# A change to a kernel

A Trainium2 kernel in raw Bass. Each change is traced through the code before it is run; then its result is given, and at the end why.

## The inputs

From the reference program:

~~~python
D_MODEL = 1024
BATCH = 1
SEQ = 512
DEPTH = 4
N_MIXERS = 3
HEAD_DIM = 64
N_HEADS = D_MODEL // HEAD_DIM
Q_BLOCK = 128
NSA_KV_GROUPS = 4
NSA_CMP_LEN = 32
NSA_CMP_STRIDE = 16
NSA_CMP_HIDDEN = 256
NSA_SEL_LEN = 64
NSA_TOP_N = 16
NSA_WINDOW = 512
NSA_IN_DIM = N_HEADS * HEAD_DIM + 6 * NSA_KV_GROUPS * HEAD_DIM + 3 * N_HEADS
SB_IN_DIM = 3 * N_HEADS * HEAD_DIM
SWA_KV_HEADS = 2
SWA_WINDOW = 128
SWA_IN_DIM = (N_HEADS + 2 * SWA_KV_HEADS) * HEAD_DIM
D_FF = 2816
CONV_WIDTH = 3
RMS_EPS = 1e-6
NEG_INF = -1e30
SEL_FORCE = 1e4
N_NSA_LAYERS = (DEPTH + 2) // 3
N_SB_LAYERS = (DEPTH + 1) // 3
N_SWA_LAYERS = DEPTH // 3
kernel_name = "hybrid_nsa_stickbreak_swasink_convffn"
_drawn_inputs = setup_inputs
def setup_inputs(seed: int = 0) -> dict:
    key = jax.random.key(seed)
    ks = jax.random.split(key, 20)
    f32 = jnp.float32
    hd = N_HEADS * HEAD_DIM
    def nrm(k, shape, fan_in):
        return jax.random.normal(k, shape, f32) * fan_in ** -0.5
    return {
        'x': jax.random.normal(ks[0], (BATCH, SEQ, D_MODEL), f32),
        'norm_g': 1.0 + 0.1 * jax.random.normal(ks[1], (DEPTH, 4, D_MODEL), f32),
        'nsa_w_in': nrm(ks[2], (N_NSA_LAYERS, D_MODEL, NSA_IN_DIM), D_MODEL),
        'nsa_cmp_pos': 0.1 * jax.random.normal(ks[3], (N_NSA_LAYERS, 2, NSA_CMP_LEN, HEAD_DIM), f32),
        'nsa_cmp_w1': nrm(ks[4], (N_NSA_LAYERS, 2, NSA_CMP_LEN * HEAD_DIM, NSA_CMP_HIDDEN), NSA_CMP_LEN * HEAD_DIM),
        'nsa_cmp_w2': nrm(ks[5], (N_NSA_LAYERS, 2, NSA_CMP_HIDDEN, HEAD_DIM), NSA_CMP_HIDDEN),
        'nsa_w_out': nrm(ks[6], (N_NSA_LAYERS, hd, D_MODEL), hd),
        'sb_w_in': nrm(ks[7], (N_SB_LAYERS, D_MODEL, SB_IN_DIM), D_MODEL),
        'sb_w_out': nrm(ks[8], (N_SB_LAYERS, hd, D_MODEL), hd),
        'swa_w_in': nrm(ks[9], (N_SWA_LAYERS, D_MODEL, SWA_IN_DIM), D_MODEL),
        'swa_sinks': 0.5 * jax.random.normal(ks[10], (N_SWA_LAYERS, N_HEADS), f32),
        'swa_w_out': nrm(ks[11], (N_SWA_LAYERS, hd, D_MODEL), hd),
        'ffn_w_up': nrm(ks[12], (DEPTH, D_MODEL, 2 * D_FF), D_MODEL),
        'ffn_conv_w': nrm(ks[13], (DEPTH, CONV_WIDTH, 2 * D_FF), CONV_WIDTH),
        'ffn_conv_b': 0.02 * jax.random.normal(ks[14], (DEPTH, 2 * D_FF), f32),
        'ffn_w_down': nrm(ks[15], (DEPTH, D_FF, D_MODEL), D_FF),
    }
def setup_inputs(seed=0):
    import zlib
    import numpy as np
    out = dict(_drawn_inputs(seed))
    spreads = {}
    factors = {}
    for name, (base, spread) in spreads.items():
        noise = np.random.default_rng([zlib.crc32(name.encode()), seed]).standard_normal(out[name].shape)
        drawn = base * np.exp(spread * noise) if base else spread * noise
        out[name] = jnp.asarray(drawn.astype(out[name].dtype))
    for name, factor in factors.items():
        out[name] = (out[name] * factor).astype(out[name].dtype)
    return out
~~~

## The kernel

This version passes the check below. Parts that the changes do not touch are left out, as marked.

~~~python
from contextlib import ExitStack
import numpy as np
import concourse.bass as bass
from concourse import mybir
F32 = mybir.dt.float32
F32R = mybir.dt.float32r
ALU = mybir.AluOpType
ACT = mybir.ActivationFunctionType
AX_X = mybir.AxisListType.X
P = 128
D = 1024
T = 512
DC = D // P
TC = T // P
DEPTH = 4
# ... lines 16 to 20 left out
DFF = 2816
FC = DFF // P
# ... lines 23 to 29 left out
RING = 4
AHEAD = 3
UP_PANELS = FC // 2
# ... lines 33 to 41 left out
MIX_UNITS = {"nsa": 28, "sb": 24, "swa": 10}
class Marks:
    def __init__(self, sem, start=0):
        self.sem, self.n, self.off, self.first = sem, start, None, start
# ... lines 46 to 50 left out
        self.off, self.first, self.per = i * per, self.n, per
# ... lines 52 to 59 left out
        self.kinds = kinds
        self.mix_u, self.out_u, self.up_u, self.down_u = [], [], [], []
        self.mix_p, self.out_p, self.up_p, self.down_p = [], [], [], []
# ... lines 63 to 79 left out
def hybrid_layers(nc, ins, out, kinds=KIND):
    plan = Plan(kinds)
    base0 = (nc.sbuf_base + 63) // 64 * 64
    with ExitStack() as ctx:
        def sem(name):
            return ctx.enter_context(nc.semaphore(name))
        K = 1024
        A_ = 96 * K
        T_ = 184 * K
# ... lines 89 to 99 left out
        xh = fixed("xh", [P, DC, T], F32R)
        xl = fixed("xl", [P, DC, T], F32R)
        w_raw = fixed("w_raw", [P, RING, 1024], F32)
        w_hi = fixed("w_hi", [P, RING, 1024], F32R)
        w_lo = fixed("w_lo", [P, RING, 1024], F32R)
        small = Space(T_, 208 * K - 128)
        ones = small("ones", [P, P], F32)
        norm_g = small("norm_g", [P, DEPTH * 4, DC], F32)
# ... lines 108 to 118 left out
        sq = norm_t("sq", [P, 4, T], F32)
        ss = norm_t("ss", [P, T], F32)
        rn = norm_t("rn", [P, T], F32)
        dh = norm_t("dh", [P, 2, T], F32)
# ... lines 123 to 125 left out
        mix_u = Space(A_, T_)("mix_u", [P, DC, T], F32)
        ffn_u = Space(16 * K, 32 * K)("ffn_u", [P, DC, T], F32)
        psum = ctx.enter_context(nc.psum_tensor("psum", [P, 8, 512], F32))
        consts_landed = sem("consts_landed")
        conv_landed = sem("conv_landed")
        x_landed = [sem(f"x_landed{k}") for k in range(DC // 2)]
        raw_landed = [sem(f"raw_landed{k}") for k in range(RING)]
        hi_done = sem("hi_done")
        split_done = sem("split_done")
        bank_done = sem("bank_done")
        units_done = sem("units_done")
# ... lines 137 to 142 left out
        sq_done = sem("sq_done")
        ss_done = sem("ss_done")
        ssum_done = sem("ssum_done")
        r_done = sem("r_done")
        u_done = sem("u_done")
        dh_done = sem("dh_done")
        h_done = sem("h_done")
        xh_done = sem("xh_done")
        x_ready = sem("x_ready")
        sqh_done = sem("sqh_done")
        ssh_done = sem("ssh_done")
        rsum_done = sem("rsum_done")
        rsum_read = sem("rsum_read")
# ... lines 156 to 170 left out
        def panel_free(pe, p, i=None, step=0):
            if p >= 2:
                pe.wait_ge(evac_v, at(i, step, v_after[p - 1]))
                if s_after[p - 1]:
                    pe.wait_ge(evac_s, s_after[p - 1])
        def bank(p, o):
            return psum[:, 4 * (p % 2) + o, :]
        def load_unit(sp, src, u, i=None):
            if u >= RING or i is not None:
                sp.wait_ge(split_done, at(i, 4, u - RING + 1))
            sp.dma_start(w_raw[:, u % RING, :], src).then_inc(raw_landed[u % RING], 16)
        def load_units(sp, w, first, u0, count, done=0):
# ... lines 183 to 192 left out
        def split_hi(act, u, i=None):
            if u >= plan.units:
                return
            act.wait_ge(raw_landed[u % RING], at(i, 16, 16 * (u // RING + 1)))
            if u >= RING or i is not None:
                act.wait_ge(units_done, at(i, 4, u - RING + 1))
            nc.scalar.activation(w_hi[:, u % RING, :], w_raw[:, u % RING, :], ACT.Copy).then_inc(hi_done, 1)
        def split_lo(dve, u, i=None):
            if u >= plan.units:
                return
            dve.wait_ge(hi_done, at(i, 4, u + 1))
            nc.vector.tensor_tensor(w_lo[:, u % RING, :], w_raw[:, u % RING, :],
                                    w_hi[:, u % RING, :].bitcast(F32), ALU.subtract).then_inc(split_done, 1)
        def split_his(act, u, count):
            count = min(count, plan.units - AHEAD - u)
            turns = count // 4 if count >= 8 else 0
            if turns:
                with act.Fori(0, turns) as i:
                    for k in range(4):
                        split_hi(act, u + k + AHEAD, i)
            for k in range(4 * turns, count):
                split_hi(act, u + k + AHEAD)
        def split_los(dve, u, count):
            count = min(count, plan.units - AHEAD - u)
            turns = count // 4 if count >= 8 else 0
            if turns:
                with dve.Fori(0, turns) as i:
                    for k in range(4):
# ... lines 221 to 241 stand in the diff
                    before(j)
                pe.wait_ge(ready or x_ready, 8 * n + 2 * j + 2)
# ... lines 244 to 250 stand in the diff
            mm = nc.tensor.matmul(bank(p, 3), ones[:], ss[:], start=True, stop=True)
            if by_token:
                for t in range(TC):
                    mm = nc.tensor.matmul(bank(p, 2)[:, t:t + 1], ss[:, t * P:(t + 1) * P], ones[:, 0:1],
                                          start=(t == 0), stop=(t == TC - 1), skip_group_check=True)
            mm.then_inc(rsum_done, 1)
        def act_rb(act, ch, n, p, by_token):
            act.wait_ge(rsum_done, n + 1)
            if by_token:
                act.wait_ge(s_chain, ch.then(nc.scalar.activation(rt[:], bank(p, 2)[:, 0:TC], ACT.Ln, bias=eps[:], scale=1.0 / D)))
                nc.scalar.activation(rt[:], rt[:], ACT.Exp, scale=-0.5)
            a = nc.scalar.activation(rb[:], bank(p, 3), ACT.Ln, bias=eps[:], scale=1.0 / D)
# ... lines 263 to 282 stand in the diff
                    dve.wait_ge(bank_done, 6 * s + 3 * half + o + 1)
                else:
                    dve.wait_ge(units_done, u_end)
                nc.vector.tensor_copy(u[:, 4 * half + o, :], bank(p, o)).then_inc(u_done, 1)
            dve.wait_ge(u_done, 8 * s + 4 * half + 4)
            dve.sem_inc(evac_v, 1)
        def pool_sum_squares(pool, ch, s):
            pool.wait_ge(sq_done, 8 * s + 2)
            m = ch.then(nc.gpsimd.tensor_tensor(ss[:], sq[:, 0, :], sq[:, 1, :], ALU.add))
            pool.wait_ge(sq_done, 8 * s + 3)
            pool.wait_ge(g_chain, m)
            m = ch.then(nc.gpsimd.tensor_tensor(ss[:], ss[:], sq[:, 2, :], ALU.add))
            pool.wait_ge(sq_done, 8 * s + 4)
            pool.wait_ge(g_chain, m)
            nc.gpsimd.tensor_tensor(ss[:], ss[:], sq[:, 3, :], ALU.add).then_inc(ss_done, 1)
        def act_rn(act, ch, s, p):
            act.wait_ge(ssum_done, s + 1)
# ... lines 300 to 344 stand in the diff
            for c in range(2, DC):
                pool.wait_ge(sqh_done, 8 * (s + 1) + c + 1)
                pool.wait_ge(ssh_done, 8 * (s + 1) + c)
# ... lines 348 to 375 stand in the diff
            col = at(i, 4, 2 * p)
            if 0 in steps:
                if i is None or p == 0:
                    act.wait_ge(conv_landed, 32 * (l + 1))
                for q in (0, 1, 2, 3):
                    o = (0, 2, 1, 3)[q]
                    cc = col + (q // 2) + FC * (q % 2)
                    act.wait_ge(xo_done, n4 + (q + 1))
                    nc.scalar.activation(cv[:, o, :], xo[:, o, 2:T + 2], ACT.Identity, bias=conv_b[:, bass.ds(cc, 1)],
                                         scale=conv_w[:, 2, bass.ds(cc, 1)]).then_inc(tap_done, 1)
# ... lines 386 to 389 left out
            if 2 in steps:
                for a in range(2):
                    act.wait_ge(prod_done, n2 + (a + 1))
                    nc.scalar.activation(ah[:, bass.ds(col + a, 1), :], cv[:, 2 + a, :], ACT.Copy).then_inc(ah_done, 1)
        def dve_ffn_panel(dve, ch, l, p, i, steps):
# ... lines 395 to 398 left out
            if 0 in steps:
                dve.wait_ge(units_done, at(i, 8, plan.up_u[l] + 4 * (p + 1)))
                if l or p:
                    dve.wait_ge(conv_done, n4)
                for q in range(4):
# ... lines 404 to 406 left out
                    nc.vector.tensor_tensor(xo[:, o, 2:T + 2], bank(pp, o), rb[:], ALU.mult).then_inc(xo_done, 1)
                dve.wait_ge(xo_done, n4 + 4)
                dve.sem_inc(evac_v, 1)
            for a in range(2):
                if 1 + a in steps:
# ... lines 412 to 417 left out
                    for o, m in zip((a, 2 + a), marks):
                        cc = col + (a + FC * (o // 2))
                        dve.wait_ge(v_chain, m)
                        nc.vector.scalar_tensor_tensor(
                            cv[:, o, :], xo[:, o, 0:T], conv_w[:, 0, bass.ds(cc, 1)], cv[:, o, :], ALU.mult, ALU.add).then_inc(conv_done, 1)
            if 3 in steps:
                for a in range(2):
                    dve.wait_ge(ah_done, n2 + (a + 1))
                    nc.vector.tensor_tensor(al[:, bass.ds(col + a, 1), :], cv[:, 2 + a, :],
                                            ah[:, bass.ds(col + a, 1), :].bitcast(F32), ALU.subtract).then_inc(a_ready, 1)
        def pool_ffn(pool, l):
            with pool.Fori(0, UP_PANELS) as i:
                for a in range(2):
                    pool.wait_ge(silu_done, i * 2 + (2 * UP_PANELS * l + a + 1))
                    pool.wait_ge(conv_done, i * 4 + (4 * UP_PANELS * l + 2 * a + 2))
# ... lines 433 to 439 stand in the diff
            with act.Fori(0, (UP_PANELS - 1) // 2) as i:
                for k in range(2):
                    for j in range(4):
                        c = u0 + 4 * (k + 1) + j + AHEAD
                        split_hi8(act, c, i)
                        act_ffn_panel(act, l, k, i, ((0,), (), (1,), (2,))[j])
            act_ffn_panel(act, l, UP_PANELS - 1, None, (0, 1, 2))
# ... lines 447 to 455 stand in the diff
            nc.scalar.activation(w_hi[:, u % RING, :], w_raw[:, u % RING, :], ACT.Copy).then_inc(hi_done, 1)
        def split_lo8(dve, u, i):
            dve.wait_ge(hi_done, i * 8 + (u + 1))
            nc.vector.tensor_tensor(w_lo[:, u % RING, :], w_raw[:, u % RING, :],
# ... lines 460 to 466 stand in the diff
            z.then_inc(zeros_set, 1)
            dve.wait_ge(zeros_set, l + 1)
            with dve.Fori(0, (UP_PANELS - 1) // 2) as i:
                ch.enter(i, 8)
                for k in range(2):
                    for j in range(4):
                        c = u0 + 4 * (k + 1) + j + AHEAD
                        split_lo8(dve, c, i)
                        dve_ffn_panel(dve, ch, l, k, i, (j,))
            ch.leave((UP_PANELS - 1) // 2)
            dve_ffn_panel(dve, ch, l, UP_PANELS - 1, None, (0, 1, 2, 3))
            d0 = plan.down_u[l]
            split_los(dve, d0, FC // 2 + 2)
# ... lines 480 to 485 stand in the diff
        slopes = tail(2048, "slopes", [P, H])
        sinks = tail(2112, "sinks", [P, H])
        mins = tail(2176, "mins", [P, 32])
# ... lines 489 to 614 left out
        o_ready = sem("o_ready")
# ... lines 616 to 625 left out
        def sp_mixer(sp, l, kind):
            u0 = plan.mix_u[l]
            j = sum(x == kind for x in kinds[:l])
            first, w = MIX_UNITS[kind], ins[kind + "_in"]
            load_units(sp, w, first * j, u0, 4, 0 if l else AHEAD)
            if l:
                sp.wait_ge(units_done, plan.mix_u[l])
# ... lines 633 to 649 left out
        def kv_panel(pe, p, us, js=range(4)):
            if 0 in js:
                panel_free(pe, p)
            for j in js:
                u = us[j]
                pe.wait_ge(split_done, u + 1)
                wh = w_hi[:, u % RING, :].rearrange("p (k c) -> p k c", k=2)
                wl = w_lo[:, u % RING, :].rearrange("p (k c) -> p k c", k=2)
# ... lines 658 to 667 left out
                mm.then_inc(units_done, 1)
        def act_k(act, l, b, c0, n_o, rep=1):
            for o in range(n_o):
                act.wait_ge(kt_done, kc_before[l] + c0 + o + 1)
                for a in range(2):
                    g = 2 * o + a
                    src = ktmp[64 * a:64 * a + 64, b, o, :].unsqueeze(1).to_broadcast([64, rep, T])
                    for e in (a, 1 - a):
                        nc.scalar.activation(kh[b][64 * e:64 * e + 64, g * rep:(g + 1) * rep, :], src, ACT.Copy).then_inc(kh_done, 1)
        def dve_k_low(dve, ch, l, b, c0, n_o, rep=1):
            for o in range(n_o):
                dve.wait_ge(kh_done, 4 * (kc_before[l] + c0 + o + 1))
# ... lines 680 to 693 left out
        def dve_q(dve, ch, l, half, p, u_end, scale, dst):
            dve.wait_ge(units_done, u_end)
# ... lines 696 to 701 left out
        def dve_k(dve, ch, l, b, p, u_end, n_o):
            dve.wait_ge(units_done, u_end)
            for o in range(n_o):
                nc.vector.tensor_tensor(ktmp[:, b, o, :], bank(p, o), rb[:], ALU.mult).then_inc(kt_done, 1)
        def act_v(act, ch, b, p, u_end):
            act.wait_ge(units_done, u_end)
# ... lines 708 to 726 left out
        def pe_attention(pe, l, kind):
# ... lines 728 to 743 left out
            def turn(it, more):
# ... lines 745 to 775 left out
        def dve_attention(dve, ch, l, kind):
# ... lines 777 to 779 left out
            def queries(it, r):
# ... lines 781 to 783 left out
                nc.vector.tensor_tensor(qs[d_, r % 2, :], qt[s_, bass.ds(it * 2 + r // 2, 1), :],
                                        qs[s_, r % 2, :].bitcast(F32), ALU.subtract).then_inc(qs_ready, 1)
            def biased(it, s):
# ... lines 787 to 797 left out
                x = nc.vector.tensor_tensor_reduce(out=sp_[:, s % 4, 0:nk * P], in0=psum[:, s % 4, 0:nk * P], in1=bias,
                                                   scale=1.0, scalar=3e38, op0=ALU.add, op1=ALU.min,
# ... lines 800 to 809 left out
            def turn(it, more):
                def output(job, steps):
# ... lines 812 to 827 left out
                    if 3 in steps:
# ... lines 829 to 832 left out
                        if kind == "nsa":
                            dve.wait_ge(oa_done, it * (n // 4) + (OM_FREE + oa0 + job - 1))
                            nc.vector.tensor_tensor(om[:, job % 2, :, :], bk, bc, ALU.mult).then_inc(om_done, 1)
                        else:
                            nc.vector.tensor_tensor(ot[:, :, bass.ds((it * R + r) * DH, DH)], bk, bc, ALU.mult).then_inc(om_done, 1)
# ... lines 838 to 876 left out
        def act_attention(act, l, kind):
# ... lines 878 to 881 left out
            def queries(it, r):
# ... lines 883 to 886 left out
                nc.scalar.activation(qs[s_, r % 2, :], qt[s_, bass.ds(it * 2 + r // 2, 1), :], ACT.Copy).then_inc(qh_done, 1)
            def turn(it, more):
# ... lines 889 to 902 left out
                def copy(s):
# ... lines 904 to 906 left out
                    nc.scalar.activation(pt[:, 1, 0:nk * P], psum[:, 5, 0:nk * P], ACT.Copy).then_inc(pts_done, 1)
# ... lines 908 to 922 left out
        def pool_attention(pool, l, kind):
# ... lines 924 to 927 left out
            def table(it, r):
# ... lines 929 to 931 left out
                nc.gpsimd.tensor_tensor(tb[:, r % 2, 0:w], dist[:, 0:w],
                                        slopes[:, bass.ds(it * R + r, 1)].to_broadcast([P, w]), ALU.mult).then_inc(tb_done, 1)
            def turn(it, more):
                def add(job):
# ... lines 936 to 941 left out
                    nc.gpsimd.tensor_tensor(dst, dst, om[:, job % 2, :, :], ALU.add).then_inc(oa_done, 1)
# ... lines 943 to 953 left out
        def pe_turn_o(pe, l, src, p, cs):
            for c in cs:
                if c >= 4:
                    pe.wait_ge(o_ready, 8 * l + c - 3)
# ... lines 958 to 960 left out
        def act_turn_o(act, l, p):
            for c in range(DC):
                act.wait_ge(ott_done, 8 * l + c + 1)
                nc.scalar.activation(xh[:, c, :], bank(p + 1, c % 4), ACT.Copy).then_inc(oh_done, 1)
        def dve_turn_o(dve, l, p):
            for c in range(DC):
                dve.wait_ge(oh_done, 8 * l + c + 1)
                nc.vector.tensor_tensor(xl[:, c, :], bank(p + 1, c % 4), xh[:, c, :].bitcast(F32), ALU.subtract).then_inc(o_ready, 1)
        def pe_out(pe, l, src):
            p, u = plan.out_p[l], plan.out_u[l]
            def turn_next(j):
                if j in (1, 2):
# ... lines 973 to 998 stand in the diff
            panel_free(pe, A)
            pe.wait_ge(gw_ready, k + 1)
            for c in range(DC):
                mm = three(bank(A, 3)[0:48, :], gwh[:, c, :], gwl[:, c, :], xh[:, c, :], xl[:, c, :], c == 0, c == DC - 1)
            mm.then_inc(gate_sum, 1)
            def hidden(j):
# ... lines 1005 to 1007 left out
                pe.wait_ge(split_done, u + 1)
                for q in range(4):
                    m, cols = 4 * (j % 4) + q, slice(CMP_HID * q, CMP_HID * (q + 1))
                    mm = three(bank(A, c)[0:NX, 0:CMP_HID], xch[c][:, m, :, :].rearrange("p g n -> p (g n)"),
                               xcl[c][:, m, :, :].rearrange("p g n -> p (g n)"), w_hi[:, u % RING, cols], w_lo[:, u % RING, cols],
                               m == 0, m == 15)
                mm.then_inc(units_done, 1)
# ... lines 1015 to 1077 left out
            pe.wait_ge(v_ready, kvs_before[l] + 2)
            pe_attention(pe, l, "nsa")
            pe.wait_ge(oa_done, OM_FREE + oa_before[l] + 2 * H)
            pe_out(pe, l, ot)
# ... lines 1082 to 1088 stand in the diff
            split_his(act, u0 + 4, 8)
            split_hi(act, u0 + 12 + AHEAD)
            for c in range(2):
                act.wait_ge(xcf_done, 2 * k + c + 1)
                nc.scalar.activation(xch[c][:], xcf[c][:], ACT.Copy).then_inc(xch_done, 1)
            split_his(act, u0 + 13, 3)
            act_k(act, l, 0, 0, 2)
            act_v(act, ch, 0, p0 + 3, u0 + 16)
            split_his(act, u0 + 16, 4)
# ... lines 1098 to 1103 left out
            act.wait_ge(units_done, u0 + 26)
# ... lines 1105 to 1111 left out
            for half in range(2):
                act.wait_ge(ca_done, 2 * k + half + 1)
                v = sp_[:, 2 * half:2 * half + 2, :]
                nc.scalar.activation(v, v, ACT.Exp, scale=-1.0).then_inc(ce_done, 1)
            act_k(act, l, 1, 2, 2)
            act_v(act, ch, 1, p0 + 5, u0 + 28)
            for i in range(TC):
                act.wait_ge(co_done, TC * k + i + 1)
                for q in range(2):
                    m = ch.then(nc.scalar.activation(ot[:, i, 512 * q:512 * q + 512], bank(p0 + 5 - i % 2, q), ACT.Copy))
                act.wait_ge(s_chain, m)
                act.sem_inc(co_ready, 1)
            act.wait_ge(k_ready, kc_before[l] + 4)
            act_attention(act, l, "nsa")
            act_turn_o(act, l, plan.out_p[l])
# ... lines 1127 to 1133 stand in the diff
            split_lo(dve, u0 + 4 + AHEAD)
            dve_q(dve, ch, l, 0, p0, u0 + 4, -SCALE, qt)
            split_los(dve, u0 + 5, 4)
            dve_q(dve, ch, l, 1, p0 + 1, u0 + 8, -SCALE, qt)
            split_los(dve, u0 + 9, 4)
            dve.wait_ge(units_done, u0 + 12)
# ... lines 1140 to 1158 left out
            for c in range(2):
                dve.wait_ge(xch_done, 2 * k + c + 1)
                nc.vector.tensor_tensor(xcl[c][:], xcf[c][:], xch[c][:].bitcast(F32), ALU.subtract).then_inc(xc_ready, 1)
# ... lines 1162 to 1166 left out
            nc.vector.tensor_tensor(glog[:], bank(p0 + 4, 3)[0:48, :], rb[0:48, :], ALU.mult).then_inc(glog_done, 1)
# ... lines 1168 to 1202 left out
            for half in range(2):
# ... lines 1204 to 1209 left out
                nc.vector.tensor_tensor(v, v, spread(0, half), ALU.subtract).then_inc(ca_done, 1)
# ... lines 1211 to 1213 left out
            for half in range(2):
                v = rows(half)
                dve.wait_ge(ce_done, 2 * k + half + 1)
                dve.wait_ge(v_chain, ch.then(nc.vector.tensor_reduce(stat(0, half), v, AX_X, ALU.add)))
                dve.wait_ge(v_chain, ch.then(nc.vector.tensor_scalar(stat(0, half), stat(0, half), 1e-30, None, ALU.max)))
                dve.wait_ge(v_chain, ch.then(nc.vector.reciprocal(stat(1, half), stat(0, half))))
                dve.wait_ge(v_chain, ch.then(nc.vector.tensor_tensor(stat(3, half), stat(1, half), stat(2, half), ALU.mult)))
                nc.vector.tensor_tensor(v, v, spread(3, half), ALU.mult).then_inc(cp_ready, 1)
# ... lines 1222 to 1233 left out
        def pool_nsa(pool, l):
# ... lines 1235 to 1238 left out
            pool.wait_ge(units_done, plan.mix_u[l] + 26)
# ... lines 1240 to 1246 left out
        def pe_swa(pe, l):
            n, u0, p0 = 2 * l, plan.mix_u[l], plan.mix_p[l]
            panel_free(pe, p0)
            for j in range(2):
                u = u0 + j
                pe.wait_ge(split_done, u + 1)
                for q in range(4):
                    c = 4 * j + q
                    if q % 2 == 0:
                        pe.wait_ge(x_ready, 8 * n + c + 2)
                    wk, wv = slice(256 * q, 256 * q + P), slice(256 * q + P, 256 * q + 2 * P)
                    three(bank(p0, 0), w_hi[:, u % RING, wk], w_lo[:, u % RING, wk], xh[:, c, :], xl[:, c, :], c == 0, c == DC - 1)
                    for t in range(TC):
                        tok = slice(t * P, (t + 1) * P)
                        mm = three(bank(p0, 2)[:, tok], xh[:, c, tok], xl[:, c, tok], w_hi[:, u % RING, wv],
# ... lines 1262 to 1269 stand in the diff
            pe.wait_ge(v_ready, kvs_before[l] + 1)
            pe_attention(pe, l, "swa")
# ... lines 1272 to 1278 stand in the diff
            for t in range(TC):
                for g in range(SG):
                    src = bank(p0, 2)[:, t * P + g * DH:t * P + (g + 1) * DH]
                    m = ch.then(nc.scalar.activation(vt[0][:, t, g * P:(g + 1) * P].rearrange("p (e d) -> p e d", d=DH),
                                                     src.unsqueeze(1).to_broadcast([P, 2, DH]), ACT.Copy, scale=rt[:, t:t + 1]))
# ... lines 1284 to 1286 left out
            split_his(act, u0 + 3, 7)
            act.wait_ge(k_ready, kc_before[l] + 1)
            act.wait_ge(q_done, qn_before[l] + 2)
            act.wait_ge(mix_landed, 16 * small_before[l])
            act_attention(act, l, "swa")
            act_turn_o(act, l, plan.out_p[l])
# ... lines 1293 to 1299 stand in the diff
            dve.wait_ge(kt_done, kc_before[l] + 1)
            dve.sem_inc(evac_v, 1)
            dve_k_low(dve, ch, l, 0, 0, 1, 2)
            split_los(dve, u0 + 3, 3)
            dve_q(dve, ch, l, 0, p0 + 1, u0 + 6, -SCALE, qt)
            split_los(dve, u0 + 6, 4)
            dve_q(dve, ch, l, 1, p0 + 2, u0 + 10, -SCALE, qt)
            dve.wait_ge(mix_landed, 16 * small_before[l])
            dve.wait_ge(v_chain, ch.then(nc.vector.tensor_scalar(neg_sinks[:], sinks[:], -1.0, None, ALU.mult)))
            dve_attention(dve, ch, l, "swa")
            dve_turn_o(dve, l, plan.out_p[l])
# ... lines 1311 to 1314 left out
            pool_attention(pool, l, "swa")
        OFF = {0: 0, 1: 512, 3: 896, 2: 1024}
        HT = 8
        def sb_banks(e):
# ... lines 1319 to 1328 stand in the diff
                for j in range(4):
                    u = u0 + 4 * k + j
                    pe.wait_ge(split_done, u + 1)
                    for q in range(2):
                        c = 2 * j + q
                        w_ = slice(512 * q, 512 * q + 512)
                        for t in range(TC):
                            tok = slice(t * P, (t + 1) * P)
                            mm = three(bank(p0 + k, t), xh[:, c, tok], xl[:, c, tok], w_hi[:, u % RING, w_], w_lo[:, u % RING, w_],
                                       c == 0, c == DC - 1)
                    mm.then_inc(units_done, 1)
            panel_free(pe, p0 + 7)
# ... lines 1341 to 1390 left out
                        scores(e + 2)
                values(HT - 1)
                pe.wait_ge(so_done, it * HT + HT)
# ... lines 1394 to 1400 stand in the diff
                act.wait_ge(units_done, u0 + 20 + 4 * half)
                for t in range(TC):
                    m = ch.then(nc.scalar.activation(sv_t[:, t, 512 * half:512 * half + 512], bank(p0 + 4 + half, t), ACT.Copy,
                                                     scale=rt[:, t:t + 1]))
# ... lines 1405 to 1407 left out
                if half == 0:
                    split_his(act, u0 + 21, 3)
            with act.Fori(0, H // HT) as it:
                ch.enter(it, 2 * HT)
                def logs(e):
# ... lines 1413 to 1417 left out
                    act.wait_ge(s_chain, ch.then(nc.scalar.activation(b, b, ACT.Exp, scale=-1.0)))
# ... lines 1419 to 1429 left out
                act.wait_ge(so_done, it * HT + HT)
            ch.leave(H // HT)
            act_turn_o(act, l, plan.out_p[l])
# ... lines 1433 to 1439 stand in the diff
                dve_q(dve, ch, l, k % 2, p0 + k, u0 + 4 * k + 4, SCALE if k < 2 else 1.0, sq_t if k < 2 else sk_t)
                for j in range(5, 8):
                    split_lo(dve, u0 + 4 * k + j + AHEAD)
            split_los(dve, u0 + 20, 4)
# ... lines 1444 to 1449 left out
            with dve.Fori(0, H // HT) as it:
                def sticks(e):
# ... lines 1452 to 1454 left out
                    nc.vector.scalar_tensor_tensor(sb_sp[:, e % 2, :], sb_banks(e), 0.0, sb_l[:, e % 2, :], ALU.max, ALU.add).then_inc(spm_done, 1)
# ... lines 1456 to 1463 left out
                    nc.vector.tensor_tensor(later[:, 2, :], part(1, 3), later[:, 0, :], ALU.add).then_inc(later_done, 1)
                def output(e):
# ... lines 1466 to 1504 left out
        def _(sp):
            sp.dma_start(norm_g[:], ins["norm_g"]).then_inc(consts_landed, 16)
            sp.dma_start(ident[:], ins["ident"]).then_inc(consts_landed, 16)
            for k in range(DC // 2):
                sp.dma_start(h[:, 2 * k:2 * k + 2, :], ins["x"][:, 2 * k:2 * k + 2, :]).then_inc(x_landed[k], 16)
                if k < AHEAD:
                    load_unit(sp, ins[kinds[0] + "_in" if kinds[0] else "w_up"][k], k)
            for l, kind in enumerate(kinds):
                if l:
                    sp.wait_ge(conv_done, 4 * UP_PANELS * l)
# ... lines 1515 to 1520 left out
            last = per * len(kinds) - 1
            for c in range(DC):
                sp.wait_ge(h_done, 8 * last + c + 1)
                sp.dma_start(out[:, c, :], h[:, c, :]).then_inc(out_landed, 16)
            sp.wait_ge(out_landed, 16 * DC)
# ... lines 1526 to 1534 left out
        def _(act):
# ... lines 1536 to 1540 left out
            for l, kind in enumerate(kinds):
                last = l == len(kinds) - 1
# ... lines 1543 to 1552 left out
        def _(dve):
# ... lines 1554 to 1556 left out
            nc.vector.memset(ones[:], 1.0).then_inc(ones_set, 1)
            dve_update(dve, -1, None, None, 0)
            for l, kind in enumerate(kinds):
                last = l == len(kinds) - 1
# ... lines 1561 to 1567 left out
        def _(pool):
# ... lines 1569 to 1571 left out
            for l, kind in enumerate(kinds):
                last = l == len(kinds) - 1
# ... lines 1574 to 1635 left out
def kernel(**inputs):
# ... lines 1637 to 1642 left out
    ins = {k: nc.dram_tensor(k, v.shape, mybir.dt.from_np(v.dtype), kind="ExternalInput").ap() for k, v in arrays.items()}
# ... lines 1644 to 1648 left out
~~~

## The check

Each version is built for the chip and then run in the instruction-level simulator with its race detector on. The run must end, and the outputs must be finite and agree with the reference within bounds. A version can fail by a data race, a semaphore race, a deadlock, NaN or inf, wrong values, a read of memory that it has not written, or a refusal by the build. The simulator fills memory that was never written with NaN and refuses most reads of bytes that still belong to an earlier tile. The race detector takes semaphore waits and drains, with what follows from them, as order. Queue order serves between TensorE's matmuls and transposes, except in the row-tile case below; on another engine it does not order a compute instruction's write after an earlier compute instruction's read, whatever the distance. It also counts as data races, when nothing orders them, two engines on one PSUM bank and 32-partition quadrant, reads included; two matmuls from different row tiles of one tiling mode into one bank and quadrant; and two Pool instructions in which different Q7 cores both read or both write the same 16 partitions, the cores being counted from each operand's start partition. A wait on an engine's compute instruction covers its earlier compute instructions. Most reads of SBUF or PSUM bytes last written under another tensor's name are refused, padding included.

## Change 1, to the kernel above

~~~diff
--- before.py
+++ after.py
@@ -221,21 +221,59 @@
                         split_lo(dve, u + k + AHEAD, i)
             for k in range(4 * turns, count):
                 split_lo(dve, u + k + AHEAD)
-        def unit_products(pe, p, u, xhi, xlo, first, last, i=None):
+        def unit_products(pe, p, u, xhi, xlo, first, last, i=None, between=None):
             pe.wait_ge(split_done, at(i, 4, u + 1))
-            unit_matmuls(p, u, xhi, xlo, first, last, last)
-        def unit_matmuls(p, u, xhi, xlo, first, last, by_bank):
+            unit_matmuls(p, u, xhi, xlo, first, last, last, between)
+        def unit_matmuls(p, u, xhi, xlo, first, last, by_bank, between=None):
             wh = w_hi[:, u % RING, :].rearrange("p (k o c) -> p k o c", k=2, c=P)
             wl = w_lo[:, u % RING, :].rearrange("p (k o c) -> p k o c", k=2, c=P)
             order = [(k, o) for o in range(4) for k in range(2)] if by_bank else [(k, o) for k in range(2) for o in range(4)]
             for k, o in order:
+                if between and k == 0:
+                    between(o)
                 nc.tensor.matmul(bank(p, o), wh[:, k, o, :], xhi(k), start=(first and k == 0), stop=False)
                 nc.tensor.matmul(bank(p, o), wl[:, k, o, :], xhi(k), start=False, stop=False)
                 mm = nc.tensor.matmul(bank(p, o), wh[:, k, o, :], xlo(k), start=False, stop=(last and k == 1))
                 if by_bank and k == 1 and o < 3:
                     mm.then_inc(bank_done, 1)
             mm.then_inc(units_done, 1)
-        def x_panel(pe, p, u0, n, i=None, step=0, turn=4, ready=None, output=False, before=None):
+        def first_panel(pe, p, u0, n):
+            panel_free(pe, p)
+            for j in range(4):
+                u = u0 + j
+                wh = w_hi[:, u % RING, :].rearrange("p (k o c) -> p k o c", k=2, c=P)
+                wl = w_lo[:, u % RING, :].rearrange("p (k o c) -> p k o c", k=2, c=P)
+                for k in range(2):
+                    c = 2 * j + k
+                    pe.wait_ge(xh_done, 8 * n + c + 1)
+                    pe.wait_ge(split_done, u + 1)
+                    for o in range(4):
+                        nc.tensor.matmul(bank(p, o), wh[:, k, o, :], xh[:, c, :], start=(c == 0), stop=False)
+                        nc.tensor.matmul(bank(p, o), wl[:, k, o, :], xh[:, c, :], start=False, stop=False)
+                    pe.wait_ge(x_ready, 8 * n + c + 1)
+                    for o in range(4):
+                        mm = nc.tensor.matmul(bank(p, o), wh[:, k, o, :], xl[:, c, :], start=False, stop=(c == DC - 1))
+                mm.then_inc(units_done, 1)
+        def after_rsum(pe, p, u0, n, by_token):
+            panel_free(pe, p)
+            def sums_taken(o):
+                if o == (2 if by_token else 3):
+                    pe.wait_ge(rsum_read, n + 1)
+            for j in range(4):
+                pe.wait_ge(split_done, u0 + j + 1)
+                unit_matmuls(p, u0 + j, lambda k: xh[:, 2 * j + k, :], lambda k: xl[:, 2 * j + k, :], j == 0, j == 3,
+                             False) if j else first_by_bank(p, u0, sums_taken)
+        def first_by_bank(p, u, before):
+            wh = w_hi[:, u % RING, :].rearrange("p (k o c) -> p k o c", k=2, c=P)
+            wl = w_lo[:, u % RING, :].rearrange("p (k o c) -> p k o c", k=2, c=P)
+            for o in range(4):
+                before(o)
+                for k in range(2):
+                    nc.tensor.matmul(bank(p, o), wh[:, k, o, :], xh[:, k, :], start=(k == 0), stop=False)
+                    nc.tensor.matmul(bank(p, o), wl[:, k, o, :], xh[:, k, :], start=False, stop=False)
+                    mm = nc.tensor.matmul(bank(p, o), wh[:, k, o, :], xl[:, k, :], start=False, stop=False)
+            mm.then_inc(units_done, 1)
+        def x_panel(pe, p, u0, n, i=None, step=0, turn=4, ready=None, output=False, before=None, between=None):
             panel_free(pe, p, i, step)
             for j in range(4):
                 if before:
@@ -244,7 +282,7 @@
                 pe_u = u0 + j
                 pe.wait_ge(split_done, at(i, turn, pe_u + 1))
                 unit_matmuls(p, pe_u, lambda k: xh[:, 2 * j + k, :], lambda k: xl[:, 2 * j + k, :], j == 0, j == 3,
-                             output and j == 3)
+                             output and j == 3, between if j == 3 else None)
         def pe_rsum(pe, n, p, by_token):
             pe.wait_ge(ssh_done, 8 * (n + 1))
             panel_free(pe, p)
@@ -263,20 +301,25 @@
             a.then_inc(rsum_read, 1)
             act.wait_ge(rsum_read, n + 1)
             nc.scalar.activation(rb[:], rb[:], ACT.Exp, scale=-0.5).then_inc(rb_done, 1)
-        def pe_post(pe, s, p):
-            panel_free(pe, p + 1)
-            pe.wait_ge(ss_done, s + 1)
-            nc.tensor.matmul(bank(p + 1, 3), ones[:], ss[:], start=True, stop=False)
-            for o in range(4):
-                pe.wait_ge(sq_done, 8 * s + 5 + o)
-                mm = nc.tensor.matmul(bank(p + 1, 3), ones[:], sq[:, o, :], start=False, stop=(o == 3))
-            mm.then_inc(ssum_done, 1)
-        def act_squares(act, s, half, u):
+        def pe_post(pe, s, p, o):
+            if o == 2:
+                panel_free(pe, p + 1)
+                pe.wait_ge(ss_done, s + 1)
+                nc.tensor.matmul(bank(p + 1, 3), ones[:], ss[:], start=True, stop=False)
+            for c in ((), (), (0,), (1,), (2, 3))[o]:
+                pe.wait_ge(sq_done, 8 * s + 5 + c)
+                mm = nc.tensor.matmul(bank(p + 1, 3), ones[:], sq[:, c, :], start=False, stop=(c == 3))
+            if o == 4:
+                mm.then_inc(ssum_done, 1)
+        def act_squares(act, s, half, p, u_end):
             if half:
                 act.wait_ge(ss_done, s + 1)
             for o in range(4):
-                act.wait_ge(u_done, 8 * s + 4 * half + o + 1)
-                nc.scalar.activation(sq[:, o, :], u[:, 4 * half + o, :], ACT.Square).then_inc(sq_done, 1)
+                if o < 3:
+                    act.wait_ge(bank_done, 6 * s + 3 * half + o + 1)
+                else:
+                    act.wait_ge(units_done, u_end)
+                nc.scalar.activation(sq[:, o, :], bank(p, o), ACT.Square).then_inc(sq_done, 1)
         def dve_take_u(dve, s, p, half, u_end, u):
             for o in range(4):
                 if o < 3:
@@ -300,45 +343,45 @@
             act.wait_ge(s_chain, ch.then(nc.scalar.activation(rn[:], bank(p + 1, 3), ACT.Ln, bias=eps[:], scale=1.0 / D)))
             nc.scalar.activation(rn[:], rn[:], ACT.Exp, scale=-0.5).then_inc(r_done, 1)
         def dve_update(dve, s, u, g_post, g_pre):
-            if u is not None:
-                dve.wait_ge(r_done, s + 1)
-            for c0 in range(0, DC, 2):
-                if u is not None:
-                    for c in (c0, c0 + 1):
-                        if c >= 2:
-                            dve.wait_ge(h_done, 8 * s + c - 1)
-                        nc.vector.scalar_tensor_tensor(dh[:, c % 2, :], u[:, c, :], norm_g[:, g_post, c:c + 1],
-                                                       rn[:], ALU.mult, ALU.mult).then_inc(dh_done, 1)
-                    for c in (c0, c0 + 1):
-                        dve.wait_ge(dh_done, 8 * s + c + 1)
-                        nc.vector.tensor_tensor(h[:, c, :], h[:, c, :], dh[:, c % 2, :], ALU.add).then_inc(h_done, 1)
-                if g_pre is not None:
-                    for c in (c0, c0 + 1):
-                        dve.wait_ge(xh_done, 8 * (s + 1) + c + 1)
-                        if s < 0:
-                            dve.wait_ge(x_landed[c // 2], 16)
-                        else:
-                            dve.wait_ge(h_done, 8 * s + c + 1)
-                        nc.vector.scalar_tensor_tensor(xl[:, c, :], h[:, c, :], norm_g[:, g_pre, c:c + 1],
-                                                       xh[:, c, :].bitcast(F32), ALU.mult, ALU.subtract).then_inc(x_ready, 1)
-                if s < 0 and c0 // 2 < AHEAD:
-                    split_lo(dve, c0 // 2)
+            def low(c):
+                dve.wait_ge(xh_done, 8 * (s + 1) + c + 1)
+                nc.vector.scalar_tensor_tensor(xl[:, c, :], h[:, c, :], norm_g[:, g_pre, c:c + 1],
+                                               xh[:, c, :].bitcast(F32), ALU.mult, ALU.subtract).then_inc(x_ready, 1)
+            if u is None:
+                for c in range(DC):
+                    dve.wait_ge(x_landed[c // 2], 16)
+                    low(c)
+                    if c % 2:
+                        split_lo(dve, c // 2)
+                return
+            dve.wait_ge(r_done, s + 1)
+            for c in range(DC):
+                if c >= 2:
+                    dve.wait_ge(h_done, 8 * s + c - 1)
+                nc.vector.scalar_tensor_tensor(dh[:, c % 2, :], u[:, c, :], norm_g[:, g_post, c:c + 1],
+                                               rn[:], ALU.mult, ALU.mult).then_inc(dh_done, 1)
+                if c and g_pre is not None:
+                    dve.wait_ge(h_done, 8 * s + c)
+                    low(c - 1)
+                dve.wait_ge(dh_done, 8 * s + c + 1)
+                nc.vector.tensor_tensor(h[:, c, :], h[:, c, :], dh[:, c % 2, :], ALU.add).then_inc(h_done, 1)
+            if g_pre is not None:
+                dve.wait_ge(h_done, 8 * s + DC)
+                low(DC - 1)
         def act_update(act, s, g_pre, first_units=False):
-            for c0 in range(0, DC, 2):
+            for c in range(DC):
                 if s < 0:
-                    act.wait_ge(x_landed[c0 // 2], 16)
-                for c in (c0, c0 + 1):
-                    if s >= 0:
-                        act.wait_ge(h_done, 8 * s + c + 1)
-                    nc.scalar.activation(xh[:, c, :], h[:, c, :], ACT.Copy, scale=norm_g[:, g_pre, c:c + 1]).then_inc(xh_done, 1)
-                for c in (c0, c0 + 1):
-                    if c >= 4:
-                        act.wait_ge(ssh_done, 8 * (s + 1) + c - 3)
-                    elif s >= 0:
-                        act.wait_ge(ssum_done, s + 1)
-                    nc.scalar.activation(sq[:, c % 4, :], h[:, c, :], ACT.Square).then_inc(sqh_done, 1)
-                if first_units and c0 // 2 < AHEAD:
-                    split_hi(act, c0 // 2)
+                    act.wait_ge(x_landed[c // 2], 16)
+                else:
+                    act.wait_ge(h_done, 8 * s + c + 1)
+                nc.scalar.activation(xh[:, c, :], h[:, c, :], ACT.Copy, scale=norm_g[:, g_pre, c:c + 1]).then_inc(xh_done, 1)
+                if c >= 4:
+                    act.wait_ge(ssh_done, 8 * (s + 1) + c - 3)
+                elif s >= 0:
+                    act.wait_ge(ssum_done, s + 1)
+                nc.scalar.activation(sq[:, c % 4, :], h[:, c, :], ACT.Square).then_inc(sqh_done, 1)
+                if first_units and c % 2:
+                    split_hi(act, c // 2)
         def pool_h_squares(pool, s):
             pool.wait_ge(sqh_done, 8 * (s + 1) + 2)
             nc.gpsimd.tensor_tensor(ss[:], sq[:, 0, :], sq[:, 1, :], ALU.add).then_inc(ssh_done, 2)
@@ -348,28 +391,31 @@
                 nc.gpsimd.tensor_tensor(ss[:], ss[:], sq[:, c % 4, :], ALU.add).then_inc(ssh_done, 1)
         def pe_ffn(pe, l, n):
             u0, p0 = plan.up_u[l], plan.up_p[l]
-            x_panel(pe, p0, u0, n)
+            first_panel(pe, p0, u0, n)
             pe_rsum(pe, n, p0 + 1, False)
-            pe.wait_ge(rsum_read, n + 1)
-            with pe.Fori(0, (UP_PANELS - 1) // 2) as i:
+            after_rsum(pe, p0 + 1, u0 + 4, n, False)
+            x_panel(pe, p0 + 2, u0 + 8, n)
+            with pe.Fori(0, (UP_PANELS - 3) // 2) as i:
                 for k in range(2):
-                    x_panel(pe, p0 + 1 + k, u0 + 4 + 4 * k, n, i, 2, 8)
+                    x_panel(pe, p0 + 3 + k, u0 + 12 + 4 * k, n, i, 2, 8)
             for half in range(2):
                 d0, p = plan.down_u[l] + FC // 2 * half, plan.down_p[l] + half
+                s = 2 * l + 1 if kinds[0] else l
                 panel_free(pe, p)
                 turns = (FC // 2 - 2) // 4
                 def down_unit(k, i=None):
                     pe.wait_ge(a_ready, at(i, 8, FC * l + 2 * k + 2))
                     off = (lambda q: 2 * k + q) if i is None else (lambda q: 8 * i + (2 * k + q))
                     unit_products(pe, p, d0 + k, lambda q: ah[:, off(q), :], lambda q: al[:, off(q), :],
-                                  k == 0, k == FC // 2 - 1, i)
+                                  k == 0, k == FC // 2 - 1, i,
+                                  (lambda o: pe_post(pe, s, p, o)) if half and k == FC // 2 - 1 else None)
                 down_unit(0)
                 with pe.Fori(0, turns) as i:
                     for k in range(1, 5):
                         down_unit(k, i)
                 for k in range(1 + 4 * turns, FC // 2):
                     down_unit(k)
-            pe_post(pe, 2 * l + 1 if kinds[0] else l, plan.down_p[l] + 1)
+            pe_post(pe, s, p, 4)
         def act_ffn_panel(act, l, p, i, steps):
             n4 = at(i, 8, 4 * (UP_PANELS * l + p))
             n2 = at(i, 4, 2 * (UP_PANELS * l + p))
@@ -433,7 +479,7 @@
                     nc.gpsimd.tensor_tensor(cv[:, 2 + a, :], cv[:, a, :], cv[:, 2 + a, :], ALU.mult).then_inc(prod_done, 1)
         def act_ffn(act, ch, l, n, s):
             u0 = plan.up_u[l]
-            split_his(act, u0, 4)
+            split_his(act, u0 + 1, 3)
             act_rb(act, ch, n, plan.up_p[l] + 1, False)
             act.wait_ge(rb_done, n + 1)
             nc.scalar.preload_act_table(ACT.Silu)
@@ -447,9 +493,10 @@
             nc.scalar.preload_act_table_set(LN_EXP)
             d0 = plan.down_u[l]
             split_his(act, d0, FC // 2 + 2)
-            act_squares(act, s, 0, ffn_u)
+            act_squares(act, s, 0, plan.down_p[l], d0 + FC // 2)
             split_his(act, d0 + FC // 2 + 2, FC // 2 - 2)
-            act_squares(act, s, 1, ffn_u)
+            act_squares(act, s, 1, plan.down_p[l] + 1, d0 + FC)
+            split_hi(act, d0 + FC + AHEAD)
         def split_hi8(act, u, i):
             act.wait_ge(raw_landed[u % RING], i * 32 + 16 * (u // RING + 1))
             act.wait_ge(units_done, i * 8 + (u - RING + 1))
@@ -460,7 +507,7 @@
                                     w_hi[:, u % RING, :].bitcast(F32), ALU.subtract).then_inc(split_done, 1)
         def dve_ffn(dve, ch, l, n, s):
             u0 = plan.up_u[l]
-            split_los(dve, u0, 4)
+            split_los(dve, u0 + 1, 3)
             dve.wait_ge(rb_done, n + 1)
             for o in range(4):
                 z = nc.vector.memset(xo[:, o, 0:2], 0.0)
@@ -480,6 +527,7 @@
             dve_take_u(dve, s, plan.down_p[l], 0, d0 + FC // 2, ffn_u)
             split_los(dve, d0 + FC // 2 + 2, FC // 2 - 2)
             dve_take_u(dve, s, plan.down_p[l] + 1, 1, d0 + FC, ffn_u)
+            split_lo(dve, d0 + FC + AHEAD)
         def tail(off, name, shape, dt=F32):
             return Space(t_start + 16 * K + 256 + 512 + off, small.end)(name, shape, dt)
         dist = tail(0, "dist", [P, T])
@@ -973,26 +1021,27 @@
                     pe_turn_o(pe, l, src, p, (2 * j + 2, 2 * j + 3))
             pe_turn_o(pe, l, src, p, range(4))
             x_panel(pe, p, u, l, ready=o_ready, output=True, before=turn_next)
-            x_panel(pe, p + 1, u + 4, l, ready=o_ready, output=True)
-            pe_post(pe, 2 * l, p + 1)
+            x_panel(pe, p + 1, u + 4, l, ready=o_ready, output=True, between=lambda o: pe_post(pe, 2 * l, p + 1, o))
+            pe_post(pe, 2 * l, p + 1, 4)
         def act_out(act, l):
             u = plan.out_u[l]
             split_his(act, u, 6)
-            act_squares(act, 2 * l, 0, mix_u)
+            act_squares(act, 2 * l, 0, plan.out_p[l], u + 4)
             split_his(act, u + 6, 2)
-            act_squares(act, 2 * l, 1, mix_u)
+            act_squares(act, 2 * l, 1, plan.out_p[l] + 1, u + 8)
+            split_hi(act, u + 8 + AHEAD)
         def dve_out(dve, l):
             u = plan.out_u[l]
             split_los(dve, u, 6)
             dve_take_u(dve, 2 * l, plan.out_p[l], 0, u + 4, mix_u)
             split_los(dve, u + 6, 2)
             dve_take_u(dve, 2 * l, plan.out_p[l] + 1, 1, u + 8, mix_u)
+            split_lo(dve, u + 8 + AHEAD)
         def pe_nsa(pe, l):
             k, n, u0, p0 = nsa_before[l], 2 * l, plan.mix_u[l], plan.mix_p[l]
-            x_panel(pe, p0, u0, n)
+            first_panel(pe, p0, u0, n)
             pe_rsum(pe, n, p0 + 1, True)
-            pe.wait_ge(rsum_read, n + 1)
-            x_panel(pe, p0 + 1, u0 + 4, n)
+            after_rsum(pe, p0 + 1, u0 + 4, n, True)
             x_panel(pe, p0 + 2, u0 + 8, n)
             kv_panel(pe, p0 + 3, [u0 + 12 + j for j in range(4)])
             A = p0 + 4
@@ -1082,7 +1131,7 @@
         qn_before = [sum({"nsa": 2, "sb": 4, "swa": 2}.get(x, 0) for x in kinds[:l]) for l in range(len(kinds))]
         def act_nsa(act, ch, l):
             k, n, u0, p0 = nsa_before[l], 2 * l, plan.mix_u[l], plan.mix_p[l]
-            split_his(act, u0, 4)
+            split_his(act, u0 + 1, 3)
             act_rb(act, ch, n, p0 + 1, True)
             act.wait_ge(mix_landed, 16 * small_before[l])
             nc.scalar.activation(gwh[:], gw[:], ACT.Copy).then_inc(gw_hi, 1)
@@ -1127,7 +1176,7 @@
             act_out(act, l)
         def dve_nsa(dve, ch, l):
             k, n, u0, p0 = nsa_before[l], 2 * l, plan.mix_u[l], plan.mix_p[l]
-            split_los(dve, u0, 4)
+            split_los(dve, u0 + 1, 3)
             dve.wait_ge(gw_hi, k + 1)
             nc.vector.tensor_tensor(gwl[:], gw[:], gwh[:].bitcast(F32), ALU.subtract).then_inc(gw_ready, 1)
             dve.wait_ge(rb_done, n + 1)
@@ -1262,8 +1311,7 @@
                                    w_lo[:, u % RING, wv], c == 0 and t == 0, c == DC - 1, skip_group_check=True)
                 mm.then_inc(units_done, 1)
             pe_rsum(pe, n, p0 + 1, True)
-            pe.wait_ge(rsum_read, n + 1)
-            x_panel(pe, p0 + 1, u0 + 2, n)
+            after_rsum(pe, p0 + 1, u0 + 2, n, True)
             x_panel(pe, p0 + 2, u0 + 6, n)
             panel_free(pe, p0 + 4)
             pe.wait_ge(k_ready, kc_before[l] + 1)
@@ -1272,7 +1320,7 @@
             pe_out(pe, l, ot)
         def act_swa(act, ch, l):
             n, u0, p0 = 2 * l, plan.mix_u[l], plan.mix_p[l]
-            split_his(act, u0, 2)
+            split_his(act, u0 + 1, 1)
             act_rb(act, ch, n, p0 + 1, True)
             split_hi(act, u0 + 2 + AHEAD)
             act_k(act, l, 0, 0, 1, 2)
@@ -1293,7 +1341,7 @@
             act_out(act, l)
         def dve_swa(dve, ch, l):
             n, u0, p0 = 2 * l, plan.mix_u[l], plan.mix_p[l]
-            split_los(dve, u0, 2)
+            split_los(dve, u0 + 1, 1)
             dve.wait_ge(rb_done, n + 1)
             split_lo(dve, u0 + 2 + AHEAD)
             dve_k(dve, ch, l, 0, p0, u0 + 2, 1)
@@ -1319,10 +1367,10 @@
             return psum[:].rearrange("p b n -> p (b n)")[:, 1536 * (e % 2):1536 * (e % 2) + NT]
         def pe_sb(pe, l):
             n, u0, p0 = 2 * l, plan.mix_u[l], plan.mix_p[l]
-            x_panel(pe, p0, u0, n)
+            first_panel(pe, p0, u0, n)
             pe_rsum(pe, n, p0 + 1, True)
-            pe.wait_ge(rsum_read, n + 1)
-            for k in range(1, 4):
+            after_rsum(pe, p0 + 1, u0 + 4, n, True)
+            for k in range(2, 4):
                 x_panel(pe, p0 + k, u0 + 4 * k, n)
             for k in range(4, 6):
                 panel_free(pe, p0 + k)
@@ -1394,7 +1442,7 @@
             pe_out(pe, l, so_t)
         def act_sb(act, ch, l):
             n, u0, p0 = 2 * l, plan.mix_u[l], plan.mix_p[l]
-            split_his(act, u0, 4)
+            split_his(act, u0 + 1, 3)
             act_rb(act, ch, n, p0 + 1, True)
             split_his(act, u0 + 4, 17)
             for half in range(2):
@@ -1433,7 +1481,7 @@
             act_out(act, l)
         def dve_sb(dve, ch, l):
             n, u0, p0 = 2 * l, plan.mix_u[l], plan.mix_p[l]
-            split_los(dve, u0, 4)
+            split_los(dve, u0 + 1, 3)
             dve.wait_ge(rb_done, n + 1)
             for k in range(4):
                 split_lo(dve, u0 + 4 * k + 4 + AHEAD)
~~~

### Trace

**Step 1. The hunks in order.**
- `unit_products`/`unit_matmuls`: new `between(o)`, called before bank o's first product.
- `first_panel`: products by chunk, on `xh_done` then `x_ready`. `after_rsum`/`first_by_bank`: the `rsum_read` wait moves inside the panel.
- `x_panel`: passes `between` at j == 3.
- `pe_post`: cut into o = 2, 3, 4; writes `bank(p + 1, 3)`; waits `ss_done`, `sq_done`.
- `act_squares`: waits `bank_done`/`units_done`, reads PSUM `bank(p, o)` where it read SBUF `u` after `u_done`.
- `dve_update`, `act_update`: per-chunk order; first units 0..3 instead of 0..2.
- `pe_ffn`: panels 0, 1, 2 unrolled, the loop takes 4 turns.
- `act_ffn`, `dve_ffn`, `act_out`, `dve_out`, nsa, swa, sb: one split moves from the start of a phase to the end of the one before.

**Step 2. Split counts at the start.** Does unit 3 get split once, and can its load arrive? `act_update` now calls `split_hi(act, c // 2)` for c = 1, 3, 5, 7, so units 0..3. `split_his(act, u0 + 1, 3)` gives 4, 5, 6. Before, it was 0..2 and then 3..6, so the set is the same. Unit 3 is below RING, so its load has no `split_done` wait; SP issues units 0..2 among the x loads and then `load_units(..., AHEAD)`. DVE calls `split_lo(dve, c // 2)` for the same four. `hi_done` order and `split_done` order match.

**Step 3. Split counts later.** `act_out` ends with unit u + 11, which is ffn's u0 + 3 (u + 8 = u0). `act_ffn` starts at u0 + 1 + 3 = u0 + 4. Each unit appears once. Unit u + 11 waits `units_done` ≥ u + 8, raised at the end of the out panel, before anything that needs this split. After the last layer `u >= plan.units` returns. No cycle here.

**Step 4. `first_panel`.** Chunk c waits `xh_done` 8n + c + 1, then `split_done`, then `x_ready` 8n + c + 1. At start, unit 0 needs chunks 0 and 1, and ACT and DVE produce both before splitting it. ACT at c = 4 waits `ssh_done` ≥ 1, and Pool raises it by 2 after c = 0 and 1. At c = 6 it waits 3, raised after sq slot 2 was read. Each bank opens with start at c == 0 and closes at c == 7. The units_done count is 4, as before. Holds.

**Step 5. `dve_update` for s ≥ 0.** c = 0: dh 0, `dh_done` 8s + 1, add gives `h_done` 8s + 1. c = 1: dh 1, then low(0) needs `xh_done` 8(s+1) + 1, which ACT gives after `h_done` 8s + 1. c = 2 waits `h_done` 8s + 1 before overwriting dh slot 0. c = 7: low(6), add. The tail waits h_done 8s + 8 and runs low(7). The engines alternate with no cycle, and `rn` still sits behind `r_done`.

**Step 6. `after_rsum`.** Could a product overwrite the sums before ACT reads them? With tokens, the sums are in banks 2 and 3; `sums_taken(2)` waits `rsum_read` n + 1, raised by the read of bank 3, and the bank 2 read completed earlier through `s_chain`. Banks 0 and 1 hold no sum. Without tokens only bank 3 is held, at o == 3. Other units follow in TensorE queue order. Closed by `pe.wait_ge(rsum_read, n + 1)`.

**Step 7. `pe_ffn` panels.** UP_PANELS = 11: panels 0, 1, 2, then (11 − 3)//2 = 4 turns of two, panels 3..10, units u0 + 12 to u0 + 43. First turn k = 0: unit u0 + 12. Last turn k = 1: u0 + 16 + 24 + 3 = u0 + 43. The total of 44 units is kept. `v_after` is built in lines left out.

**Step 8. `pe_post` inside the last unit.** Could PE wait for a square that waits for PE? o = 2 waits `sq_done` 8s + 5, the square of half-1 bank 0; ACT needs `bank_done` 6s + 4, incremented after bank 0's last product in this same unit. o = 3 waits 8s + 6, bank 1, already closed. o = 4 comes after `units_done`. `ss_done` s + 1 depends on half 0's squares, which are earlier. In the down panel k == 10 lies in `range(9, 11)`, outside the loop, so the lambda runs once for each bank. No deadlock.

**Step 9. ACT squares against DVE copies.** Before, ACT waited `u_done` 8s + 4·half + o + 1, raised by DVE's copy out of the bank, and then read SBUF. That wait is removed. Now both do the following, with s = 0, half = 0, o = 0:
- ACT: `act.wait_ge(bank_done, 6 * s + 3 * half + o + 1)` = 1, then `nc.scalar.activation(sq[:, o, :], bank(p, o), ACT.Square)`.
- DVE: `dve.wait_ge(bank_done, 6 * s + 3 * half + o + 1)` = 1, then `nc.vector.tensor_copy(u[:, 4 * half + o, :], bank(p, o))`.

Both read all 128 partitions of the same bank after the same increment. Does another line order them? ACT in `act_out` runs `split_his(act, u, 6)` and then the squares. Its waits are `raw_landed` and `units_done`; a raw load waits `split_done`, but only for DVE splits placed before `dve_take_u`. DVE waits `hi_done` for splits that ACT issues before its squares. Neither engine waits for the other's access to bank 0. At o = 3 both wait `units_done` u + 4 and read bank 3. Half 1's `ss_done` wait comes from Pool, fed by ACT's own squares; DVE's copies of half 1 have no partner wait either.

The Trainium skill's page on PSUM says that two different engines on one bank and quadrant collide, ScalarE read with VectorE read included, and that readers mostly get wrong data. The check counts such a pair as a race. The open question of an ordering line is answered by the printed bodies of both helpers: there is none.

**Step 10. Write after the new read.** Does the next use of the bank cover ACT's read? PE waits `ss_done`, which follows half 0's squares, before `pe_post` writes `bank(p + 1, 3)`, and every `sq_done` in `pe_post` before later panels, so that hazard closes. Reuse of `sq` in half 1 is held by `ss_done`.

**Step 11. Weighing.** Splits, chunk order, rsum banks and the interleaved post-sum look consistent, with no stall found before layer 0's output projection. There ACT and DVE read the same bank on the same trigger, unordered on every schedule. The forecast is a data race by PSUM bank conflict, first met in `act_squares` against `dve_take_u` at half 0.

Verdict before the run: it fails with a data race (chance of passing: 3 in 100).

### Result

The version failed with a data race.

~~~text
PsumBankConflict: PSUM bank conflict (core 0): DVE READ(psum) and the earlier Activation READ(psum) both use PSUM bank 0, partitions 0-31, and nothing orders them: the earlier instruction is Activation instruction #317 and engine DVE is only synchronized with Activation instructions through #316.
Prior Instruction I-12811 : ACT Activation wait:S[bank_done]>=1 out=[dt.float32@sq_65_set:[[2048, 128], [1, 512]]] in=[dt.float32@psum_set:[[4096, 128], [1, 512]], 0, 1, 0] func=ActivationFunctionType.Square  update:S[sq_done]++1
Current Instruction I-16824 : DVE TensorCopy wait:S[bank_done]>=1 out=[dt.float32@mix_u_71_set:[[4096, 128], [1, 512]]] in=[dt.float32@psum_set:[[4096, 128], [1, 512]]]  update:S[u_done]++1
~~~

## Trying a fix

Step 9 found this fault: ACT #317, the Square of `act_squares`, and DVE's TensorCopy of `dve_take_u` both wait only `bank_done` >= 1 and read bank 0. A repair must order them. Holding the copy on `sq_done` also makes `evac_v` cover the square.

~~~diff
--- before.py
+++ after.py
@@ -327,4 +327,5 @@
                 else:
                     dve.wait_ge(units_done, u_end)
+                dve.wait_ge(sq_done, 8 * s + 4 * half + o + 1)
                 nc.vector.tensor_copy(u[:, 4 * half + o, :], bank(p, o)).then_inc(u_done, 1)
             dve.wait_ge(u_done, 8 * s + 4 * half + 4)
~~~

Each square raises `sq_done` to 8s + 4 half + o + 1, the count its copy now waits for, in both output projection and FFN. The squares still read PSUM early and wait for no copy of the same half. Half 1 needs `ss_done` and earlier splits, which need at most half 0's copies, so no cycle appears. The risk is a second fault in the rearranged panels or split order, partly in left-out lines, and it looks small. Chance of passing: 85 in 100.

The patched version passed the check.

The run confirms that the one wait orders the two reads for every caller of `dve_take_u`, `dve_out` and `dve_ffn` alike, and that no second fault follows in the simulator; the patched version was not run on a chip. It cures the fault and keeps the squares on PSUM. It gives up the overlap of each Square with the copy of its own bank.

## Why change 1 failed

The rule is that two engines on one PSUM bank and quadrant need an order even when both only read. It stands in the check and on the Trainium skill's PSUM page, which measured ScalarE-read with VectorE-read raising `PSUM_COLLISION` and mostly wrong data, so overlapping reads would do harm on a chip. Before the change the squares waited `u_done` and read the SBUF copy `u`, so DVE alone read these product banks.

The trace in hindsight. The forecast was right, and step 9 decided it. Recounted, these numbers hold: splits 0..3, then 4..6; (11 − 3)//2 = 4 turns; units to u0 + 43, 44 in all; `sq_done` 8s + 5 needs `bank_done` 6s + 4. Step 7 left `v_after` to unseen lines, and step 2 relied on `load_units`, whose body is left out. The patched version keeps the moved splits, `first_panel`, `after_rsum` and the interleaved `pe_post`, and it passes, which settles those doubts for the simulator only.

To carry over. When a consumer is moved from an SBUF copy to the PSUM bank itself, list every other engine that reads or writes that bank and quadrant, whatever it waits for, and find what orders the two accesses. Here the removed wait on the copy would have kept the two reads apart.
